# A change to a kernel

A Trainium2 kernel in raw Bass. Each change is traced through the code before it is run; then its result is given, and at the end why.

## The inputs

From the reference program:

~~~python
D_MODEL = 1024
BATCH = 1
SEQ = 256
DEPTH = 2
HEAD_DIM = 64
ROPE_THETA = 10000.0
NORM_EPS = 1e-6
A_HEADS = 8
IDX_HEADS = 4
IDX_DIM = 64
IDX_TOPK_MAX = 256
B_HEADS = 8
B_KV_HEADS = 2
WINDOW = 128
C_HEADS = 8
MOBA_BLOCK = 256
MOBA_TOPK = 3
C_Q_CHUNK = 64
Q_BLOCK = 128
N_BRANCH = 3
BRANCH_WIDTH = 8 * HEAD_DIM
D_FF = 4 * D_MODEL
IN_SIZES = (
    A_HEADS * HEAD_DIM, HEAD_DIM, HEAD_DIM,
    IDX_HEADS * IDX_DIM, IDX_DIM, IDX_HEADS,
    B_HEADS * HEAD_DIM, B_KV_HEADS * HEAD_DIM, B_KV_HEADS * HEAD_DIM,
    C_HEADS * HEAD_DIM, C_HEADS * HEAD_DIM, C_HEADS * HEAD_DIM,
    N_BRANCH * D_MODEL,
)
N_IN = sum(IN_SIZES)
kernel_name = 'hybrid_dsa_swa_moba_gated_block'
_drawn_inputs = setup_inputs
def setup_inputs(seed: int = 0) -> dict:
    key = jax.random.key(seed)
    ks = jax.random.split(key, 10)
    f32 = jnp.float32
    x = jax.random.normal(ks[0], (BATCH, SEQ, D_MODEL), f32)
    norm1 = 1.0 + 0.01 * jax.random.normal(ks[1], (DEPTH, D_MODEL), f32)
    w_in = jax.random.normal(ks[2], (DEPTH, D_MODEL, N_IN), f32) * D_MODEL ** -0.5
    sinks = 0.5 * jax.random.normal(ks[3], (DEPTH, B_HEADS), f32)
    w_branch = jax.random.normal(ks[4], (DEPTH, N_BRANCH, BRANCH_WIDTH, D_MODEL), f32) * BRANCH_WIDTH ** -0.5
    w_out = jax.random.normal(ks[5], (DEPTH, D_MODEL, D_MODEL), f32) * D_MODEL ** -0.5
    norm2 = 1.0 + 0.01 * jax.random.normal(ks[6], (DEPTH, D_MODEL), f32)
    w_ff1 = jax.random.normal(ks[7], (DEPTH, D_MODEL, D_FF), f32) * D_MODEL ** -0.5
    w_ff2 = jax.random.normal(ks[8], (DEPTH, D_FF, D_MODEL), f32) * D_FF ** -0.5
    norm_f = 1.0 + 0.01 * jax.random.normal(ks[9], (D_MODEL,), f32)
    return {'x': x, 'norm1': norm1, 'w_in': w_in, 'sinks': sinks, 'w_branch': w_branch,
            'w_out': w_out, 'norm2': norm2, 'w_ff1': w_ff1, 'w_ff2': w_ff2, 'norm_f': norm_f}
def setup_inputs(seed=0):
    import zlib
    import numpy as np
    out = dict(_drawn_inputs(seed))
    spreads = {}
    factors = {'norm1': 3.817, 'sinks': 6.477, 'norm2': 4.346, 'norm_f': 5.637}
    for name, (base, spread) in spreads.items():
        noise = np.random.default_rng([zlib.crc32(name.encode()), seed]).standard_normal(out[name].shape)
        drawn = base * np.exp(spread * noise) if base else spread * noise
        out[name] = __import__('jax').numpy.asarray(drawn.astype(out[name].dtype))
    for name, factor in factors.items():
        out[name] = (out[name] * factor).astype(out[name].dtype)
    return out
~~~

## The kernel

This version passes the check below. Parts that the changes do not touch are left out, as marked.

~~~python
from contextlib import ExitStack
import concourse.bass as bass
from concourse import mybir
F32 = mybir.dt.float32
F32R = mybir.dt.float32r
BF16 = mybir.dt.bfloat16
ALU = mybir.AluOpType
ACT = mybir.ActivationFunctionType
AX = mybir.AxisListType
P = 128
SEQ = 256
MT = SEQ // P
D = 1024
KT = D // P
HD = 64
DFF = 4096
LAYERS = 2
EPS = 1e-6
QKV = 3268
GATES = 3 * D
N_IN = QKV + GATES
CW = 512
KU = 4
SHORT = QKV % CW
CHUNKS = 1 + N_IN // CW
QKV_CHUNKS = 1 + QKV // CW
RING = 4
RAW = 2
FFC = DFF // CW
K_STRAIGHT = 10
K_GATES = 2 * QKV_CHUNKS
# ... lines 32 to 41 stand in the diff
C_Q, C_K, C_V = 1732, 2244, 2756
SCALE = HD ** -0.5
IDX_SCALE = (64 ** -0.5) * (4 ** -0.5)
TOPK = SEQ // 4
ROUNDS = TOPK // 8
TAKEN = -3.0e38
MASKED = -1.0e30
# ... lines 49 to 52 left out
BRANCH_INDEX = {"a": 0, "b": 1, "c": 2}
# ... lines 54 to 78 left out
def program(nc, x, norm1, w_in, sinks, w_branch, w_out, norm2, w_ff1, w_ff2, norm_f, rope, masks,
            identity, out):
    win_v = w_in.rearrange("l (k p) n -> p (l k) n", p=P)
    wbr_v = w_branch.rearrange("l b (k p) n -> p (l b k) n", p=P)
    wout_v = w_out.rearrange("l (k p) n -> p (l k) n", p=P)
    wup_v = w_ff1.rearrange("l (k p) n -> p (l k) n", p=P)
    wdown_v = w_ff2.rearrange("l (k p) n -> p (l k) n", p=P)
    x_v = x.rearrange("b (m p) d -> p (b m) d", p=P)
    out_v = out.rearrange("b (m p) d -> p (b m) d", p=P)
    with ExitStack() as ctx:
        def sb(name, shape, dt=F32):
            return ctx.enter_context(nc.sbuf_tensor(name, shape, dt))
        def sem(name):
            return ctx.enter_context(nc.semaphore(name))
        bank = [ctx.enter_context(nc.psum_tensor(f"bank{i}", [P, 512], F32)) for i in range(8)]
        raw = sb("raw", [P, RAW, KU, CW])
        w_hi = sb("w_hi", [P, RING, KU, CW], F32R)
        w_lo = sb("w_lo", [P, RING, KU, CW], F32R)
        xs = sb("xs", [P, MT, D])
        h_hi = sb("h_hi", [P, KT, SEQ], F32R)
# ... lines 99 to 106 stand in the diff
        gate_flat = gate[:, :, :].rearrange("p m n -> p (m n)")
        rt1 = gate_flat[:, 0:1280]
        rt2 = gate_flat[:, 1280:2560]
        relu_dots = gate_flat[:, 2560:2560 + 4 * 384].rearrange("p (h n) -> p h n", h=4)
        score = gate_flat[:, 5632:6016]
        picked = gate_flat[:, 5120:5504]
        up_relu = gate_flat[:, 0:1024].rearrange("p (m n) -> p m n", m=MT)
# ... lines 114 to 119 stand in the diff
        k_pair = sb("k_pair", [P, 4, MT, P])
        prob = sb("prob", [P, 2, 768])
        part = prob[:, :, :].rearrange("p a n -> p (a n)")[:, 0:1024].rearrange("p (m n) -> p m n", m=MT)
        prob_t = sb("prob_t", [P, 768])
        o_sb = sb("o_sb", [P, 2, 2, P])
        rope_sb = sb("rope_sb", [P, MT, 2, HD])
        causal_f = sb("causal_f", [P, 384])
        mask_b = sb("mask_b", [P, 3, 384], BF16)
        table_out = sb("table_out", [P, 1])
        causal_bias = sb("causal_bias", [P, 384])
        ident = sb("ident", [P, P])
        ident_neg = sb("ident_neg", [P, P], BF16)
        zeros = sb("zeros", [P, CW], BF16)
        top8 = sb("top8", [P, 2, 8])
# ... lines 134 to 141 stand in the diff
        row_max = sb("row_max", [P, 2, 4])
        neg_max = sb("neg_max", [P, 2, 4])
        row_sum = sb("row_sum", [P, 2, 4])
        sink_arg = sb("sink_arg", [P, 2, 4])
        sink_exp = sb("sink_exp", [P, 2, 4])
        row_inv = sb("row_inv", [P, 2, 4])
        raw_in = [sem(f"raw_in{i}") for i in range(RAW)]
        x_in = [sem(f"x_in{c}") for c in range(2)]
        ident_in, const_in, small_in, out_sent, gf_in = (sem(n) for n in (
            "ident_in", "const_in", "small_in", "out_sent", "gf_in"))
        hi_ready = sem("hi_ready")
        lo_ready = sem("lo_ready")
        mm_done = sem("mm_done")
        x_ready = sem("x_ready")
        const_ready = sem("const_ready")
        consts_set = sem("consts_set")
# ... lines 158 to 160 left out
        half_lo = sem("half_lo")
        ssq_ready = sem("ssq_ready")
        rstd_ready = sem("rstd_ready")
# ... lines 164 to 181 left out
        relu_ready = sem("relu_ready")
        sq_ready = sem("sq_ready")
        act_t = sem("act_t")
        act_t_hi = sem("act_t_hi")
# ... lines 186 to 192 stand in the diff
            return l * (2 * CHUNKS) + (n + 1)
        def unit_no(l, k, it=None):
            n = l * UNITS + k
            return n if it is None else n + it * RING
        def half_no(l, k, m, it=None):
            n = l * (2 * UNITS) + (2 * k + m + 1 + 2 * RING)
            return n if it is None else n + it * (2 * RING)
        class Count:
            def __init__(self, per_layer):
                self.per_layer, self.n = per_layer, 0
            def one_more(self):
                self.n += 1
# ... lines 205 to 226 stand in the diff
                        col = i * (2 * CW) + (SHORT + (j // 2) * CW)
                        load(l, 2 + j, win_v[:, bass.ds(l * KT + (j % 2) * KU, KU), bass.ds(col, CW)], it=i)
                for r in range(6):
                    c, b = r // 3, BRANCH_INDEX[BRANCHES[r % 3]]
                    load(l, K_BRANCH + r, wbr_v[:, bass.ds(l * 12 + b * KU, KU), c * CW:(c + 1) * CW])
                for r in range(4):
                    load(l, K_OUT + r, wout_v[:, bass.ds(l * KT + (r // 2) * KU, KU),
                                              (r % 2) * CW:(r % 2 + 1) * CW])
                for r in range(2):
# ... lines 236 to 255 stand in the diff
            act.dma_start(ident[:, :], identity).then_inc(ident_in, 16)
# ... lines 257 to 264 stand in the diff
                    n = n + it * (RING // RAW)
                act.wait_ge(raw_in[k % RAW], n * 16)
                act.wait_ge(mm_done, half_no(l, k - RING, 1, it))
                act.activation(w_hi[:, k % RING, :, 0:width], raw[:, k % RAW, :, 0:width],
                               ACT.Copy).then_inc(hi_ready, 1)
            def half_high(l, group, c, gains):
                for b in range(2):
                    act.wait_ge(half_t, l * 12 + (4 * group + 2 * c + b + 1))
                    src = bank[(6, 4)[c] + b]
                    kt = 4 * c + 2 * b
                    if gains is None:
                        act.activation(h_hi[:, kt:kt + 2, :], src[:, :].rearrange("p (a n) -> p a n", a=2),
                                       ACT.Copy, scale=0.5).then_inc(half_hi, 1)
                    else:
                        act.activation(h_hi[:, kt, :], src[:, 0:SEQ], ACT.Identity, bias=0.0,
                                       scale=gain[:, gains, kt:kt + 1])
# ... lines 281 to 290 stand in the diff
                if e < QKV_CHUNKS:
                    if e == 0:
                        dst, src = proj[:, m, 0:SHORT], src[:, 0:SHORT]
                    else:
                        lo = SHORT + (e - 1) * CW
                        dst = proj[:, m, lo:lo + CW]
                        src = src[:, :]
                    act.activation(dst, src, ACT.Identity, bias=0.0,
                                   scale=rstd[:, m:m + 1]).then_inc(proj_ready, 1)
                else:
                    g = e - QKV_CHUNKS
                    act.activation(gate[:, m, g * CW:(g + 1) * CW], src[:, :], ACT.Tanh, bias=0.0,
                                   scale=rstd_half[:, m:m + 1]).then_inc(proj_ready, 1)
            def take_t(l, kind, step):
# ... lines 305 to 311 left out
                else:
                    b, p = STEPS[step]
                    act.activation(br_hi[:, 4 * BRANCH_INDEX[b] + p, :], src, ACT.Copy).then_inc(t_taken, 1)
            def exponentials(l, s):
# ... lines 316 to 323 left out
                for n in range(4):
                    lo, w = (0, 256) if n < 2 else (256, 128)
                    act.activation(prob[:, par, 384 * (n % 2) + lo:384 * (n % 2) + lo + w],
                                   bank[2 + n % 2][:, lo:lo + w], ACT.Exp, bias=neg_max[:, par, n:n + 1],
                                   scale=SCALE, accum_out=row_sum[:, par, n:n + 1]).then_inc(exp_done, 1)
                if STEPS[s][0] == "b":
                    act.wait_ge(sink_arg_ready, l * 4 + (s - 2) + 1)
                    act.activation(sink_exp[:, par, :], sink_arg[:, par, :], ACT.Exp).then_inc(sink_exp_ready, 1)
# ... lines 332 to 347 stand in the diff
            with act.Fori(0, LAYERS) as l:
                high(l, 0, width=SHORT)
                act.wait_ge(small_in, l * 48 + 48)
                half_high(l, 0, 0, 0)
                high(l, 1, width=SHORT)
                half_high(l, 0, 1, 0)
                high(l, 2)
                sum_squares(l, 0)
                high(l, 3)
                act.wait_ge(rstd_ready, l * 2 + 1)
                for m in range(MT):
                    take_proj(l, 0, 1, m)
                with act.Fori(0, 2) as i:
                    for j in range(2):
                        high(l, 4 + 2 * j, it=i)
                        high(l, 5 + 2 * j, it=i)
                        for m in range(MT):
                            act.wait_ge(mm_done, half_no(l, 3 + 2 * j, m, i))
                            act.activation(proj[:, m, bass.ds(i * (2 * CW) + (SHORT + j * CW), CW)],
                                           bank[2 * (1 - j) + m][:, :], ACT.Identity, bias=0.0,
                                           scale=rstd[:, m:m + 1]).then_inc(proj_ready, 1)
                for u in range(K_OUT - K_STRAIGHT):
# ... lines 370 to 377 left out
                    last = k < K_BRANCH and k % 2 == 1
# ... lines 379 to 394 left out
                high(l, K_OUT + 2)
                high(l, K_OUT + 3)
                half_high(l, 1, 1, None)
                high(l, K_OUT + 4)
                high(l, K_OUT + 5)
# ... lines 400 to 418 stand in the diff
            for c in range(2):
                dve.wait_ge(x_in[c], 16)
                dve.sem_inc(x_ready, 2)
            def low(l, k, it=None, width=CW):
                dve.wait_ge(hi_ready, unit_no(l, k, it) + 1)
                dve.tensor_tensor(w_lo[:, k % RING, :, 0:width], raw[:, k % RAW, :, 0:width],
                                  w_hi[:, k % RING, :, 0:width].bitcast(F32),
                                  ALU.subtract).then_inc(lo_ready, 1)
            def half_low(l, group, c, gains):
                for b in range(2):
                    dve.wait_ge(half_hi, l * 12 + (4 * group + 2 * c + b + 1))
                    src = bank[(6, 4)[c] + b]
                    kt = 4 * c + 2 * b
                    if gains is None:
                        dve.scalar_tensor_tensor(
                            h_lo[:, kt:kt + 2, :], src[:, :].rearrange("p (a n) -> p a n", a=2), 0.5,
                            h_hi[:, kt:kt + 2, :].bitcast(F32), ALU.mult, ALU.subtract).then_inc(half_lo, 1)
                        continue
                    for a in range(2):
                        ins = dve.scalar_tensor_tensor(
# ... lines 439 to 445 stand in the diff
                    dve.tensor_tensor(cols, cols, bank[banks + m][:, :], ALU.add).then_inc(x_ready, 1)
            def maxima(l, own, s):
                par, b = s % 2, STEPS[s][0]
                dve.wait_ge(s_done, l * 2 * NS + 2 * s + 2)
# ... lines 450 to 453 left out
                dve.wait_ge(dve_step, own.value(l))
                if b != "b":
                    dve.tensor_scalar(neg_max[:, par, :], row_max[:, par, :], -SCALE, None,
                                      ALU.mult).then_inc(neg_ready, 1)
# ... lines 458 to 460 left out
                dve.scalar_tensor_tensor(
                    neg_max[:, par, :].rearrange("p (m h) -> p m h", m=2),
                    row_max[:, par, :].rearrange("p (m h) -> p m h", m=2), -SCALE, sk,
                    ALU.mult, ALU.min).then_inc(neg_ready, 1)
# ... lines 465 to 471 left out
            def inverse_sums(l, own, s):
                par = s % 2
                dve.wait_ge(exp_done, l * 4 * NS + 4 * s + 4)
                if STEPS[s][0] == "b":
                    dve.wait_ge(sink_exp_ready, l * 4 + (s - 2) + 1)
                    dve.tensor_tensor(row_sum[:, par, :], row_sum[:, par, :], sink_exp[:, par, :],
                                      ALU.add).then_inc(dve_step, own.one_more())
                    dve.wait_ge(dve_step, own.value(l))
                dve.reciprocal(row_inv[:, par, :], row_sum[:, par, :]).then_inc(dve_step, own.one_more())
                return own.n
            def normalise(l, own, s, n):
                par = s % 2
                dve.wait_ge(pv_done, l * NO + (s - 2) + 1)
                dve.wait_ge(dve_step, own.value(l, n))
                dve.tensor_tensor(
                    o_sb[:, par, :, :].rearrange("p m (h d) -> p (m h) d", h=2),
                    bank[7][:, 0:256].rearrange("p (a d) -> p a d", a=4),
                    row_inv[:, par, :].unsqueeze(2).to_broadcast([P, 4, HD]), ALU.mult).then_inc(o_ready, 1)
            def out_low(l, s):
# ... lines 491 to 493 left out
                kt = 4 * BRANCH_INDEX[b] + p
                dve.tensor_tensor(br_lo[:, kt, :], bank[6][:, 0:SEQ], br_hi[:, kt, :].bitcast(F32),
                                  ALU.subtract).then_inc(ot_lo, 1)
            def index_scores(l, own, s):
                dve.wait_ge(exp_done, l * 4 * NS + 4 * s + 4)
                for j in range(2):
                    h = 2 * s + j
                    for m, lo, w in ((1, 0, 256), (0, 256, 128)):
                        cols = score[:, lo:lo + w]
                        wt = proj[:, m, I_W + h:I_W + h + 1]
                        if h == 0:
                            dve.tensor_scalar(cols, relu_dots[:, h, lo:lo + w], wt, None,
                                              ALU.mult).then_inc(dve_step, own.one_more())
                        else:
                            dve.wait_ge(dve_step, own.value(l, own.n - 1))
                            dve.scalar_tensor_tensor(cols, relu_dots[:, h, lo:lo + w], wt, cols, ALU.mult,
                                                     ALU.add).then_inc(dve_step, own.one_more())
            def settled(l, own):
                dve.wait_ge(dve_step, own.value(l))
# ... lines 513 to 522 left out
            with dve.Fori(0, LAYERS) as l:
# ... lines 524 to 530 left out
                dve.tensor_scalar(sink_neg[:, :], sink_raw[:, :], -1.0, None,
                                  ALU.mult).then_inc(dve_step, own.one_more())
                low(l, 3)
                with dve.Fori(0, 2) as i:
                    for j in range(RING):
                        low(l, 4 + j, it=i)
                inverse = {}
                for u in range(K_OUT - K_STRAIGHT):
                    k = K_STRAIGHT + u
                    if 3 <= u <= NS:
                        maxima(l, own, u - 1)
                    low(l, k + 2)
# ... lines 543 to 549 stand in the diff
                        dve.wait_ge(dve_step, own.value(l))
                        dve.sem_inc(chosen, 1)
                    if 4 <= u <= NS + 1:
# ... lines 553 to 556 left out
                    if u == FIRST_A:
                        dve.wait_ge(dve_step, own.value(l))
                        dve.scalar_tensor_tensor(mask_b[:, 2, :], picked[:, :], TAKEN, causal_f[:, :],
                                                 ALU.is_gt, ALU.add).then_inc(chosen, 1)
# ... lines 561 to 564 left out
                    if k >= K_BRANCH:
                        r = k - K_BRANCH
                        c, b = r // 3, BRANCH_INDEX[BRANCHES[r % 3]]
                        for m in range(MT):
# ... lines 569 to 575 left out
                            dve.scalar_tensor_tensor(dst, gate[:, m, b * D + c * CW:b * D + (c + 1) * CW], 1.0,
                                                     bank[2 * (r % 2) + m][:, :], ALU.add,
                                                     ALU.mult).then_inc(part_ready, 1)
                    if k == K_BRANCH + 4:
                        half_low(l, 1, 0, None)
                assert own.n == DVE_PER_LAYER, (own.n, DVE_PER_LAYER)
                low(l, K_OUT + 2)
                low(l, K_OUT + 3)
                half_low(l, 1, 1, None)
                low(l, K_OUT + 4)
                add_to_x(l, 0, K_OUT + 2, 0)
                low(l, K_OUT + 5)
# ... lines 588 to 633 stand in the diff
                inverse_rms(l * 2 + 1, lambda n: l * POOL_PER_LAYER + n)
                for n, (col, heads, chunks, shared) in enumerate(sections):
                    if n:
# ... lines 637 to 639 left out
                    t1 = rt1[:, 0:2 * heads * HD].rearrange("p (m h d) -> p m h d", m=MT, d=HD)
# ... lines 641 to 647 left out
                    pool.tensor_tensor(t2[:, :, :, half:HD], v[:, :, :, 0:half],
                                       sn[:, :, :, half:HD].to_broadcast([P, MT, heads, half]),
                                       ALU.mult).then_inc(pool_step, 1)
                    pool.wait_ge(pool_step, l * POOL_PER_LAYER + (3 + n + 1))
# ... lines 652 to 656 left out
                    pool.tensor_tensor(v, t1, t2, ALU.add).then_inc(rope_done, 1)
                for r in range(6):
# ... lines 659 to 661 left out
                    for m in range(MT):
# ... lines 663 to 665 left out
                        cols = merged[:, m, c * CW:(c + 1) * CW]
                        pool.tensor_tensor(cols, cols, part[:, m, :], ALU.add).then_inc(part_added, 1)
                inverse_rms(l * 2 + 2, lambda n: l * POOL_PER_LAYER + (8 + n))
                def square(chunk, first=False):
                    for m in range(MT):
                        pool.wait_ge(relu_ready, l * 2 * FFC + chunk * 2 + m + 1)
                        if not first:
                            pool.wait_ge(act_t, l * 2 * FFC + chunk * 2)
# ... lines 674 to 694 stand in the diff
                                pauses[n // 4]()
                            n += 1
                            ins = pe.matmul(bank[banks + m][:, 0:width], a[:, kt, rows],
                                            w[:, slot, kt, 0:width],
                                            start=first and kt == 0 and p == 0,
                                            stop=last and kt == KU - 1 and p == 2)
                    ins.then_inc(mm_done, 1)
            def rows_of(t, n):
                return t[:, KU * n:KU * (n + 1), :]
            def transpose_half(l, group, c, src):
                for b in range(2):
                    for a in range(2):
                        for m in range(MT):
                            kt = 4 * c + 2 * b + a
# ... lines 709 to 736 left out
            def scores(l, s):
# ... lines 738 to 742 left out
                    pe.wait_ge(exp_done, l * 4 * NS + 4 * s)
                if s == FIRST_A:
                    pe.wait_ge(chosen, l * 2 + 2)
# ... lines 746 to 752 stand in the diff
                for m, keys, lo in ((1, 256, 0), (0, 128, 256)):
                    for j in range(2):
                        rows = slice(HD * j, HD * j + HD)
# ... lines 756 to 787 left out
            with pe.Fori(0, LAYERS) as l:
                pe.wait_ge(x_ready, l * 8 + 2)
                transpose_half(l, 0, 0, xs)
                for r in range(2):
                    pauses = {}
                    if r == 0:
                        def x_half():
# ... lines 795 to 803 stand in the diff
                        def free(m, j=j):
                            if j == 0:
                                pe.wait_ge(proj_ready, proj_no(l, 0) + i * 4)
                            if j == 2:
                                pe.wait_ge(proj_ready, proj_no(l, m + 1) + i * 4)
                        unit(l, 2 + j, rows_of(h_hi, j % 2), rows_of(h_lo, j % 2), banks, j % 2 == 0, j % 2 == 1,
                             it=i, free=free)
                for u in range(K_OUT - K_STRAIGHT):
                    k = K_STRAIGHT + u
                    pauses = {}
# ... lines 814 to 824 left out
                    if k < K_BRANCH:
                        e, r = k // 2, k % 2
                        def free(m):
                            if r == 0:
                                pe.wait_ge(proj_ready, proj_no(l, 2 * (e - 1) + m + 1))
# ... lines 830 to 840 left out
                    def free(m):
                        if r >= 2:
                            pe.wait_ge(part_ready, l * 12 + 2 * (r - 2) + m + 1)
                    if r == 4:
                        def merged_half():
                            pe.wait_ge(part_added, l * 8 + 4)
                            transpose_half(l, 1, 0, merged)
                        pauses[3] = merged_half
                    unit(l, k, rows_of(br_hi, b), rows_of(br_lo, b), 2 * (r % 2), True, True, free=free,
# ... lines 850 to 864 stand in the diff
                            transpose_half(l, 2, 0, xs)
                        pauses[2] = x_half
# ... lines 867 to 892 stand in the diff
                                kt = 2 * b + a
# ... lines 894 to 914 stand in the diff
    angle = np.arange(SEQ, dtype=np.float32)[:, None] * inv.astype(np.float32)[None, :]
    c, s = np.cos(angle), np.sin(angle)
# ... lines 917 to 923 stand in the diff
    for at, m, keys in ((0, 1, 256), (256, 0, 128)):
# ... lines 925 to 931 stand in the diff
    from concourse.bass_utils import run_bass_kernel_spmd
    def features_on_rows(a):
        return a.reshape(LAYERS, KT, P).transpose(2, 0, 1).reshape(P, LAYERS * KT)
# ... lines 935 to 945 left out
~~~

## The check

Each version is built for the chip and then run in the instruction-level simulator with its race detector on. The run must end, and the outputs must be finite and agree with the reference within bounds. A version can fail by a data race, a semaphore race, a deadlock, NaN or inf, wrong values, a read of memory that it has not written, or a refusal by the build. The simulator fills memory that was never written with NaN and refuses most reads of bytes that still belong to an earlier tile.

## Change 1, to the kernel above

~~~diff
--- before.py
+++ after.py
@@ -32,10 +32,12 @@
 K_BRANCH = K_GATES + 2 * (GATES // CW)
 K_OUT = K_BRANCH + 6
 K_UP0 = K_OUT + 4
-K_LOOP = K_UP0 + 2
-K_DOWN7 = K_LOOP + 4 * (FFC - 1)
+K_UP1 = K_UP0 + 2
+K_LOOP = K_UP1 + RING
+MLP_ROUNDS = (FFC - 2) // 2
+K_DOWN7 = K_UP1 + RING * (FFC - 1)
 UNITS = K_DOWN7 + 2
-assert UNITS % RING == 0 and (K_LOOP - 2) % RING == 0
+assert UNITS % RING == 0 and FFC % 2 == 0 and K_DOWN7 == K_LOOP + 2 * RING * MLP_ROUNDS
 A_Q, A_K, A_V = 0, 512, 576
 I_Q, I_K, I_W = 640, 896, 960
 B_Q, B_K, B_V = 964, 1476, 1604
@@ -99,8 +101,8 @@
         h_lo = sb("h_lo", [P, KT, SEQ], F32R)
         br_hi = sb("br_hi", [P, 12, SEQ], F32R)
         br_lo = sb("br_lo", [P, 12, SEQ], F32R)
-        act_hi = br_hi[:, 0:KU, :]
-        act_lo = br_lo[:, 0:KU, :]
+        act_hi = [br_hi[:, KU * n:KU * (n + 1), :] for n in range(2)]
+        act_lo = [br_lo[:, KU * n:KU * (n + 1), :] for n in range(2)]
         proj = sb("proj", [P, MT, QKV])
         merged = proj[:, :, 0:D]
         gate = sb("gate", [P, MT, GATES])
@@ -114,6 +116,7 @@
         up_sq = gate_flat[:, 1024:2048].rearrange("p (m n) -> p m n", m=MT)
         squares = gate_flat[:, 2048:4096].rearrange("p (m n) -> p m n", m=MT)
         gain_f = gate_flat[:, 4096:5120]
+        mask_f = gate_flat[:, 4096:4864].rearrange("p (a n) -> p a n", a=2)
         normed = gate_flat[:, 0:2048].rearrange("p (m n) -> p m n", m=MT)
         q_t = sb("q_t", [P, 2, SEQ])
         k_t = sb("k_t", [P, 2, SEQ])
@@ -134,8 +137,8 @@
         gain = sb("gain", [P, 2, KT])
         sink_neg = sb("sink_neg", [P, 8])
         sink_raw = sb("sink_raw", [P, 8])
-        consts = sb("consts", [P, 4, 2])
-        ssq = sb("ssq", [P, MT])
+        consts = sb("consts", [P, 3, MT])
+        ssq = sb("ssq", [P, 2, MT])
         var = sb("var", [P, 2, MT])
         rstd = sb("rstd", [P, MT])
         rstd_half = sb("rstd_half", [P, MT])
@@ -186,7 +189,8 @@
         act_t_lo = sem("act_t_lo")
         dve_step = sem("dve_step")
         pool_step = sem("pool_step")
-        y_ready = sem("y_ready")
+        gained = [sem(f"gained{c}") for c in range(2)]
+        y_ready = [sem(f"y_ready{m}") for m in range(MT)]
         table_ready = sem("table_ready")
         wait_passed = sem("wait_passed")
         def proj_no(l, n):
@@ -205,22 +209,23 @@
                 return 1
             def value(self, l, n=None):
                 return l * self.per_layer + (self.n if n is None else n)
+        CONSTS = 4
         DVE_PER_LAYER = 1 + 2 * 4 + 1 + 4 * ROUNDS + 4 * NO + 4 + NO
         POOL_PER_LAYER = 2 * 3 + 5
         block = ctx.enter_context(nc.Block())
         @block.sync
         def _(sp):
             sp.sem_inc(lo_ready, RAW)
-            for c in range(2):
-                sp.dma_start(xs[:, :, c * CW:(c + 1) * CW], x_v[:, :, c * CW:(c + 1) * CW]).then_inc(x_in[c], 16)
+            sp.dma_start(xs[:, :, 0:CW], x_v[:, :, 0:CW]).then_inc(x_in[0], 16)
             def load(l, k, source, it=None, width=CW):
                 sp.wait_ge(lo_ready, unit_no(l, k, it) + 1)
                 sp.dma_start(raw[:, k % RAW, :, 0:width], source).then_inc(raw_in[k % RAW], 16)
             with sp.Fori(0, LAYERS) as l:
-                load(l, 0, win_v[:, bass.ds(l * KT, KU), 0:SHORT], width=SHORT)
+                sp.wait_ge(lo_ready, unit_no(l, 0) + 1)
                 sp.dma_start(gain[:, 0, :], norm1[:, bass.ds(l * KT, KT)]).then_inc(small_in, 16)
                 sp.dma_start(gain[:, 1, :], norm2[:, bass.ds(l * KT, KT)]).then_inc(small_in, 16)
                 sp.dma_start(sink_raw[:, :], sinks[bass.ds(l, 1), :].to_broadcast([P, 8])).then_inc(small_in, 16)
+                load(l, 0, win_v[:, bass.ds(l * KT, KU), 0:SHORT], width=SHORT)
                 load(l, 1, win_v[:, bass.ds(l * KT + KU, KU), 0:SHORT], width=SHORT)
                 with sp.Fori(0, (K_BRANCH - 2) // RING) as i:
                     for j in range(RING):
@@ -236,20 +241,21 @@
                     load(l, K_UP0 + r, wup_v[:, bass.ds(l * KT + r * KU, KU), 0:CW])
                 with sp.Fori(0, FFC - 1) as i:
                     for r in range(2):
-                        load(l, K_LOOP + r, wup_v[:, bass.ds(l * KT + r * KU, KU), bass.ds((i + 1) * CW, CW)],
+                        load(l, K_UP1 + r, wup_v[:, bass.ds(l * KT + r * KU, KU), bass.ds((i + 1) * CW, CW)],
                              it=i)
                     for r in range(2):
-                        load(l, K_LOOP + 2 + r, wdown_v[:, bass.ds(l * (DFF // P) + i * KU, KU),
+                        load(l, K_UP1 + 2 + r, wdown_v[:, bass.ds(l * (DFF // P) + i * KU, KU),
                                                         r * CW:(r + 1) * CW], it=i)
                 for r in range(2):
                     load(l, K_DOWN7 + r, wdown_v[:, bass.ds(l * (DFF // P) + (FFC - 1) * KU, KU),
                                                  r * CW:(r + 1) * CW])
             sp.wait_ge(act_t, 2 * FFC * LAYERS)
             sp.dma_start(gain_f, norm_f.rearrange("(o n) -> o n", o=1).to_broadcast([P, D])).then_inc(gf_in, 16)
-            for m in range(MT):
-                sp.wait_ge(y_ready, m + 1)
-                sp.dma_start(out_v[:, m, :], normed[:, m, :]).then_inc(out_sent, 16)
-            sp.wait_ge(out_sent, 16 * MT)
+            for c in range(2):
+                sp.wait_ge(y_ready[0], c + 1)
+                sp.dma_start(out_v[:, 0, c * CW:(c + 1) * CW],
+                             normed[:, 0, c * CW:(c + 1) * CW]).then_inc(out_sent, 16)
+            sp.wait_ge(out_sent, 16 * 2 * MT)
         @block.scalar
         def _(act):
             act.sem_inc(proj_ready, 1)
@@ -257,8 +263,9 @@
             act.wait_ge(zero_ready, 1)
             act.activation(table_out[:, :], zeros[:, 0:1], ACT.Exp).then_inc(table_ready, 1)
             act.wait_ge(raw_in[0], 16)
+            act.dma_start(xs[:, :, CW:D], x_v[:, :, CW:D]).then_inc(x_in[1], 16)
             act.dma_start(rope_sb[:, :, :, :], rope).then_inc(const_in, 16)
-            act.dma_start(mask_b[:, 0:2, :], masks).then_inc(const_in, 16)
+            act.dma_start(mask_f, masks).then_inc(const_in, 16)
             def high(l, k, it=None, width=CW):
                 n = l * (UNITS // RAW) + (k // RAW + 1)
                 if it is not None:
@@ -281,10 +288,11 @@
                         act.activation(h_hi[:, kt + 1, :], src[:, SEQ:512], ACT.Identity, bias=0.0,
                                        scale=gain[:, gains, kt + 1:kt + 2]).then_inc(half_hi, 1)
             def sum_squares(l, which):
-                act.wait_ge(x_ready, l * 8 + 4 * (which + 1))
-                for m in range(MT):
-                    act.activation(squares[:, m, :], xs[:, m, :], ACT.Square,
-                                   accum_out=ssq[:, m:m + 1]).then_inc(ssq_ready, 1)
+                for c in range(2):
+                    act.wait_ge(x_ready, l * 8 + 4 * which + 2 * c + 2)
+                    for m in range(MT):
+                        act.activation(squares[:, m, c * CW:(c + 1) * CW], xs[:, m, c * CW:(c + 1) * CW],
+                                       ACT.Square, scale=D ** -0.5, accum_out=ssq[:, c, m:m + 1]).then_inc(ssq_ready, 1)
             def take_proj(l, e, k, m, it=None):
                 act.wait_ge(mm_done, half_no(l, k, m, it))
                 src = bank[(2 * (e % 2) if e < 5 else 0) + m]
@@ -332,16 +340,16 @@
             def take_probs(l, s):
                 act.wait_ge(pt_done, l * 2 * NO + 2 * (s - 2) + 1)
                 act.activation(prob_t[:, 0:512], bank[4][:, :], ACT.Copy).then_inc(pt1_taken, 1)
-            def hidden_high(l, it):
+            def hidden_high(l, chunk, parity):
                 for b in range(2):
-                    act.wait_ge(act_t, l * 2 * FFC + it * 2 + b + 1)
-                    act.activation(act_hi[:, 2 * b:2 * b + 2, :],
+                    act.wait_ge(act_t, l * 2 * FFC + chunk * 2 + b + 1)
+                    act.activation(act_hi[parity][:, 2 * b:2 * b + 2, :],
                                    bank[6 + b][:, :].rearrange("p (a n) -> p a n", a=2),
                                    ACT.Copy).then_inc(act_t_hi, 1)
-            def take_up(l, k, it, chunk):
+            def take_up(l, k, chunk, it=None, first_chunk=False):
                 for m in range(MT):
                     act.wait_ge(mm_done, half_no(l, k + 1, m, it))
-                    if it is not None:
+                    if not first_chunk:
                         act.wait_ge(sq_ready, l * 2 * FFC + chunk * 2)
                     act.activation(up_relu[:, m, :], bank[m][:, :], ACT.Relu,
                                    scale=rstd[:, m:m + 1]).then_inc(relu_ready, 1)
@@ -400,19 +408,34 @@
                 half_high(l, 2, 0, 1)
                 half_high(l, 2, 1, 1)
                 sum_squares(l, 1)
-                high(l, K_LOOP)
-                high(l, K_LOOP + 1)
+                high(l, K_UP1)
+                high(l, K_UP1 + 1)
                 act.wait_ge(rstd_ready, l * 2 + 2)
-                take_up(l, K_UP0, None, 0)
-                hidden_high(l, 0)
-                with act.Fori(0, FFC - 1) as i:
-                    high(l, K_LOOP + 2, it=i)
-                    high(l, K_LOOP + 3, it=i)
-                    take_up(l, K_LOOP, i, i + 1)
-                    high(l, K_LOOP + 4, it=i)
-                    high(l, K_LOOP + 5, it=i)
-                    hidden_high(l, i + 1)
+                take_up(l, K_UP0, 0, first_chunk=True)
+                high(l, K_UP1 + 2)
+                hidden_high(l, 0, 0)
+                high(l, K_UP1 + 3)
+                take_up(l, K_UP1, 1)
+                high(l, K_UP1 + 4)
+                hidden_high(l, 1, 1)
+                high(l, K_UP1 + 5)
+                with act.Fori(0, MLP_ROUNDS) as i:
+                    for a in range(2):
+                        k = K_LOOP + RING * a
+                        high(l, k + 2, it=i * 2)
+                        high(l, k + 3, it=i * 2)
+                        take_up(l, k, i * 2 + (2 + a), it=i * 2)
+                        high(l, k + 4, it=i * 2)
+                        hidden_high(l, i * 2 + (2 + a), a)
+                        high(l, k + 5, it=i * 2)
             sum_squares(LAYERS - 1, 2)
+            act.wait_ge(rstd_ready, 2 * LAYERS + 1)
+            for c in range(2):
+                act.wait_ge(gained[c], MT)
+                cols = normed[:, 1, c * CW:(c + 1) * CW]
+                act.activation(cols, cols, ACT.Identity, bias=0.0, scale=rstd[:, 1:2]).then_inc(y_ready[1], 1)
+                act.wait_ge(y_ready[1], c + 1)
+                act.dma_start(out_v[:, 1, c * CW:(c + 1) * CW], cols).then_inc(out_sent, 16)
         @block.vector
         def _(dve):
             dve.memset(zeros[:, :], 0.0).then_inc(zero_ready, 1)
@@ -439,7 +462,7 @@
                             h_lo[:, kt + a, :], src[:, a * SEQ:(a + 1) * SEQ], gain[:, gains, kt + a:kt + a + 1],
                             h_hi[:, kt + a, :].bitcast(F32), ALU.mult, ALU.subtract)
                     ins.then_inc(half_lo, 1)
-            def add_to_x(l, c, k, banks, count=None):
+            def add_to_x(l, c, k, banks):
                 for m in range(MT):
                     dve.wait_ge(mm_done, half_no(l, k, m))
                     cols = xs[:, m, c * CW:(c + 1) * CW]
@@ -543,7 +566,7 @@
                     if 1 <= u <= 2:
                         index_scores(l, own, u - 1)
                     if u == 2:
-                        dve.wait_ge(const_ready, 3)
+                        dve.wait_ge(const_ready, CONSTS)
                         dve.wait_ge(dve_step, own.value(l))
                         dve.scalar_tensor_tensor(picked[:, :], score[:, :], IDX_SCALE, causal_bias[:, :],
                                                  ALU.mult, ALU.add).then_inc(dve_step, own.one_more())
@@ -588,46 +611,61 @@
                 half_low(l, 2, 0, 1)
                 add_to_x(l, 1, K_OUT + 3, 2)
                 half_low(l, 2, 1, 1)
-                low(l, K_LOOP)
-                low(l, K_LOOP + 1)
-                def hidden_low(chunk):
+                def hidden_low(chunk, parity):
                     for b in range(2):
                         dve.wait_ge(act_t_hi, l * 2 * FFC + chunk * 2 + b + 1)
-                        dve.tensor_tensor(act_lo[:, 2 * b:2 * b + 2, :],
+                        dve.tensor_tensor(act_lo[parity][:, 2 * b:2 * b + 2, :],
                                           bank[6 + b][:, :].rearrange("p (a n) -> p a n", a=2),
-                                          act_hi[:, 2 * b:2 * b + 2, :].bitcast(F32),
+                                          act_hi[parity][:, 2 * b:2 * b + 2, :].bitcast(F32),
                                           ALU.subtract).then_inc(act_t_lo, 1)
-                hidden_low(0)
-                with dve.Fori(0, FFC - 1) as i:
-                    for j in range(RING):
-                        low(l, K_LOOP + 2 + j, it=i)
-                    hidden_low(i + 1)
+                for j in range(3):
+                    low(l, K_UP1 + j)
+                hidden_low(0, 0)
+                low(l, K_UP1 + 3)
+                low(l, K_UP1 + 4)
+                hidden_low(1, 1)
+                low(l, K_UP1 + 5)
+                with dve.Fori(0, MLP_ROUNDS) as i:
+                    for a in range(2):
+                        for j in range(3):
+                            low(l, K_LOOP + RING * a + 2 + j, it=i * 2)
+                        hidden_low(i * 2 + (2 + a), a)
+                        low(l, K_LOOP + RING * a + 5, it=i * 2)
                 add_to_x(l, 0, K_DOWN7, 2)
                 add_to_x(l, 1, K_DOWN7 + 1, 4)
-            dve.wait_ge(rstd_ready, 2 * LAYERS + 1)
             dve.wait_ge(gf_in, 16)
             for m in range(MT):
-                dve.scalar_tensor_tensor(normed[:, m, :], xs[:, m, :], rstd[:, m:m + 1], gain_f,
-                                         ALU.mult, ALU.mult).then_inc(y_ready, 1)
+                dve.tensor_tensor(normed[:, m, CW:D], xs[:, m, CW:D], gain_f[:, CW:D],
+                                  ALU.mult).then_inc(gained[1], 1)
+            dve.wait_ge(rstd_ready, 2 * LAYERS + 1)
+            for c in range(2):
+                dve.wait_ge(gained[c], 1)
+                cols = normed[:, 0, c * CW:(c + 1) * CW]
+                dve.tensor_scalar(cols, cols, rstd[:, 0:1], None, ALU.mult).then_inc(y_ready[0], 1)
         @block.gpsimd
         def _(pool):
-            for n, value in enumerate((1.0 / D, EPS, -0.5, 0.5)):
+            for n, value in enumerate((-0.5, 0.5, EPS)):
                 pool.memset(consts[:, n, :], value).then_inc(consts_set, 1)
-            pool.wait_ge(consts_set, 4)
+            pool.wait_ge(consts_set, 3)
             pool.wait_ge(ident_in, 16)
             pool.tensor_scalar(ident_neg[:, :], ident[:, :], MASKED, None, ALU.mult).then_inc(const_ready, 1)
             pool.wait_ge(const_in, 32)
-            pool.tensor_copy(causal_f[:, :], mask_b[:, 0, :]).then_inc(const_ready, 1)
-            pool.tensor_scalar(causal_bias[:, :], mask_b[:, 0, :], MASKED, None, ALU.mult).then_inc(const_ready, 1)
-            def inverse_rms(count, done):
-                pool.wait_ge(ssq_ready, count * 2)
-                pool.tensor_tensor(var[:, 0, :], ssq[:, :], consts[:, 0, :], ALU.mult).then_inc(pool_step, 1)
+            pool.tensor_copy(mask_b[:, 0:2, :], mask_f).then_inc(const_ready, 1)
+            pool.tensor_copy(causal_f[:, :], mask_f[:, 0, :]).then_inc(const_ready, 1)
+            pool.tensor_scalar(causal_bias[:, :], mask_f[:, 0, :], MASKED, None, ALU.mult).then_inc(const_ready, 1)
+            def inverse_rms(count, done, final=False):
+                pool.wait_ge(ssq_ready, count * 4)
+                pool.tensor_tensor(var[:, 0, :], ssq[:, 0, :], ssq[:, 1, :], ALU.add).then_inc(pool_step, 1)
                 pool.wait_ge(pool_step, done(1))
-                pool.tensor_tensor(var[:, 1, :], var[:, 0, :], consts[:, 1, :], ALU.add).then_inc(pool_step, 1)
+                pool.tensor_tensor(var[:, 1, :], var[:, 0, :], consts[:, 2, :], ALU.add).then_inc(pool_step, 1)
                 pool.wait_ge(pool_step, done(2))
-                pool.tensor_tensor(rstd[:, :], var[:, 1, :], consts[:, 2, :], ALU.pow).then_inc(pool_step, 1)
+                power = pool.tensor_tensor(rstd[:, :], var[:, 1, :], consts[:, 0, :], ALU.pow)
+                if final:
+                    power.then_inc(rstd_ready, 1)
+                    return
+                power.then_inc(pool_step, 1)
                 pool.wait_ge(pool_step, done(3))
-                pool.tensor_tensor(rstd_half[:, :], rstd[:, :], consts[:, 3, :], ALU.mult).then_inc(rstd_ready, 1)
+                pool.tensor_tensor(rstd_half[:, :], rstd[:, :], consts[:, 1, :], ALU.mult).then_inc(rstd_ready, 1)
             sections = ((A_Q, 9, 2, ((8, 0),)), (I_Q, 5, 3, ((4, 1),)), (B_Q, 10, 4, ((8, 2), (9, 3))),
                         (C_Q, 8, 5, ()), (C_K, 8, 6, ()))
             with pool.Fori(0, LAYERS) as l:
@@ -674,21 +712,30 @@
                         pool.tensor_tensor(up_sq[:, m, :], up_relu[:, m, :], up_relu[:, m, :],
                                            ALU.mult).then_inc(sq_ready, 1)
                 square(0, first=True)
-                with pool.Fori(0, FFC - 1) as i:
-                    square(i + 1)
-            inverse_rms(2 * LAYERS + 1, lambda n: LAYERS * POOL_PER_LAYER + n)
+                square(1)
+                with pool.Fori(0, MLP_ROUNDS) as i:
+                    for a in range(2):
+                        square(i * 2 + (2 + a))
+            pool.wait_ge(gf_in, 16)
+            pool.wait_ge(x_ready, LAYERS * 8 + 2)
+            for m in range(MT):
+                pool.tensor_tensor(normed[:, m, 0:CW], xs[:, m, 0:CW], gain_f[:, 0:CW],
+                                   ALU.mult).then_inc(gained[0], 1)
+            inverse_rms(2 * LAYERS + 1, lambda n: LAYERS * POOL_PER_LAYER + n, final=True)
         @block.tensor
         def _(pe):
             pe.wait_ge(ident_in, 16)
             pe.sem_inc(mm_done, 2 * RING)
             def unit(l, k, left_hi, left_lo, banks, first, last, it=None, width=CW, free=None, pauses=None,
-                     start_flag=None):
+                     left=None):
                 slot, n = k % RING, 0
                 pe.wait_ge(lo_ready, unit_no(l, k, it) + 1 + RAW)
                 for m in range(MT):
                     if free:
                         free(m)
                     for kt in range(KU):
+                        if left and m == 0 and kt % 2 == 0:
+                            left(kt // 2)
                         rows = slice(m * P, (m + 1) * P)
                         for p, (a, w) in enumerate(((left_hi, w_hi), (left_hi, w_lo), (left_lo, w_hi))):
                             if pauses and n % 4 == 0 and n // 4 in pauses:
@@ -746,7 +793,7 @@
                 kb = k_t[:, KEY_JOB[s] % 2, :]
                 if b != "i":
                     if s == 2:
-                        pe.wait_ge(const_ready, 3)
+                        pe.wait_ge(const_ready, CONSTS)
                     for j in range(2):
                         pe.matmul(bank[2 + j][:, 0:384], ident_neg[:, :],
                                   mask_b[:, {"c": 0, "b": 1, "a": 2}[b], :], start=True, stop=False)
@@ -795,9 +842,10 @@
                             pe.wait_ge(x_ready, l * 8 + 4)
                             transpose_half(l, 0, 1, xs)
                         pauses[4] = x_half
-                    pe.wait_ge(half_lo, l * 12 + 2 * r + 2)
+                    def left(b):
+                        pe.wait_ge(half_lo, l * 12 + 2 * r + b + 1)
                     unit(l, r, rows_of(h_hi, r), rows_of(h_lo, r), 0, r == 0, r == 1, width=SHORT,
-                         pauses=pauses)
+                         pauses=pauses, left=left)
                 with pe.Fori(0, 2) as i:
                     for j in range(RING):
                         banks = 2 - 2 * (j // 2)
@@ -850,15 +898,11 @@
                          pauses=pauses)
                 for r in range(4):
                     pauses = {}
-                    if r == 0:
-                        pe.wait_ge(half_lo, l * 12 + 6)
                     if r == 1:
                         def merged_half():
                             pe.wait_ge(part_added, l * 8 + 8)
                             transpose_half(l, 1, 1, merged)
                         pauses[2] = merged_half
-                    if r == 2:
-                        pe.wait_ge(half_lo, l * 12 + 8)
                     if r == 3:
                         def x_half():
                             pe.wait_ge(x_ready, l * 8 + 6)
@@ -867,26 +911,31 @@
                     def free(m):
                         if r < 2:
                             pe.wait_ge(part_ready, l * 12 + 8 + 2 * r + m + 1)
+                    def left(b):
+                        if r % 2 == 0:
+                            pe.wait_ge(half_lo, l * 12 + 4 + r + b + 1)
                     unit(l, K_OUT + r, rows_of(h_hi, r // 2), rows_of(h_lo, r // 2), 2 * (r % 2), r < 2, r >= 2,
-                         free=free, pauses=pauses)
-                def up(k, it=None, chunk=None):
+                         free=free, pauses=pauses, left=left)
+                def up(k, chunk, it=None, pause=None, first_chunk=False):
                     for r in range(2):
-                        def free(m):
-                            if r == 0 and chunk is not None:
-                                pe.wait_ge(relu_ready, l * 2 * FFC + chunk * 2)
                         pauses = {}
-                        if r == 0 and chunk is None:
+                        if first_chunk and r == 0:
                             def x_half():
                                 pe.wait_ge(x_ready, l * 8 + 8)
                                 transpose_half(l, 2, 1, xs)
                             pauses[3] = x_half
-                        if chunk is None:
-                            pe.wait_ge(half_lo, l * 12 + 10 + 2 * r)
+                        if r == 1 and pause:
+                            pauses[0] = pause
+                        def free(m):
+                            if r == 0 and not first_chunk:
+                                pe.wait_ge(relu_ready, l * 2 * FFC + chunk * 2)
+                        def left(b):
+                            if first_chunk:
+                                pe.wait_ge(half_lo, l * 12 + 8 + 2 * r + b + 1)
                         unit(l, k + r, rows_of(h_hi, r), rows_of(h_lo, r), 0, r == 0, r == 1, it=it, free=free,
-                             pauses=pauses)
+                             pauses=pauses, left=left)
                 def transpose_hidden(chunk):
-                    for m in range(MT):
-                        pe.wait_ge(sq_ready, l * 2 * FFC + chunk * 2 + 2)
+                    pe.wait_ge(sq_ready, l * 2 * FFC + chunk * 2 + 2)
                     for b in range(2):
                         for a in range(2):
                             for m in range(MT):
@@ -894,21 +943,28 @@
                                 ins = pe.transpose(bank[6 + b][:, a * SEQ + m * P:a * SEQ + (m + 1) * P],
                                                    up_sq[:, m, kt * P:(kt + 1) * P], ident[:, :])
                         ins.then_inc(act_t, 1)
-                def down(k, chunk, last, it=None):
-                    pe.wait_ge(act_t_lo, l * 2 * FFC + chunk * 2 + 2)
+                def down(k, chunk, parity, it=None, last=False):
                     for r in range(2):
-                        unit(l, k + r, act_hi, act_lo, 2 + 2 * r, False, last, it=it)
-                up(K_UP0)
+                        def left(b):
+                            if r == 0:
+                                pe.wait_ge(act_t_lo, l * 2 * FFC + chunk * 2 + b + 1)
+                        pauses = {}
+                        if r == 1 and not last:
+                            pauses[0] = lambda: transpose_hidden(chunk + 1)
+                        unit(l, k + r, act_hi[parity], act_lo[parity], 2 + 2 * r, False, last, it=it,
+                             pauses=pauses, left=left)
+                up(K_UP0, 0, first_chunk=True)
                 pe.wait_ge(zero_ready, 1)
-                pe.wait_ge(const_ready, 3)
+                pe.wait_ge(const_ready, CONSTS)
                 for n in range(2, 6):
                     pe.matmul(bank[n][:, :], ident_neg[:, :], zeros[:, :], start=True, stop=False)
-                transpose_hidden(0)
-                with pe.Fori(0, FFC - 1) as i:
-                    up(K_LOOP, it=i, chunk=i + 1)
-                    down(K_LOOP + 2, i, False, it=i)
-                    transpose_hidden(i + 1)
-                down(K_DOWN7, FFC - 1, True)
+                up(K_UP1, 1, pause=lambda: transpose_hidden(0))
+                down(K_UP1 + 2, 0, 0)
+                with pe.Fori(0, MLP_ROUNDS) as i:
+                    for a in range(2):
+                        up(K_LOOP + RING * a, i * 2 + (2 + a), it=i * 2)
+                        down(K_LOOP + RING * a + 2, i * 2 + (1 + a), 1 - a, it=i * 2)
+                down(K_DOWN7, FFC - 1, (FFC - 1) % 2, last=True)
 def rotation_table():
     import numpy as np
     inv = 1.0 / (np.float32(10000.0) ** (np.arange(0, HD, 2, dtype=np.float32) / np.float32(HD)))
@@ -917,7 +973,6 @@
     table = np.stack([np.concatenate([c, c], 1), np.concatenate([-s, s], 1)], 1)
     return np.ascontiguousarray(table.reshape(MT, P, 2, HD).transpose(1, 0, 2, 3).astype(np.float32))
 def mask_table():
-    import ml_dtypes
     import numpy as np
     row, key = np.arange(P)[:, None], np.arange(SEQ)[None, :]
     table = np.zeros((P, 2, 384), np.float32)
@@ -925,7 +980,7 @@
         diff = (row + m * P) - key[:, :keys]
         table[:, 0, at:at + keys] = diff < 0
         table[:, 1, at:at + keys] = (diff < 0) | (diff >= 128)
-    return table.astype(ml_dtypes.bfloat16)
+    return table
 def kernel(x, norm1, w_in, sinks, w_branch, w_out, norm2, w_ff1, w_ff2, norm_f):
     import numpy as np
     import concourse.bacc as bacc
~~~

### Trace

1. Hunks, in order.
- Constants: `K_UP1`, `K_LOOP = K_UP1 + RING`, `MLP_ROUNDS`, the assert.
- `act_hi`/`act_lo`: two parities inside `br_hi`/`br_lo`.
- `mask_f`: gate_flat 4096:4864.
- `consts` becomes three rows and `ssq` becomes [P,2,MT].
- Semaphores `gained[2]` and `y_ready[MT]`; `CONSTS = 4`.
- SP: loads only half 0 of `xs`, gains before load 0, new output DMAs.
- ACT: `xs` half 1, float mask DMA, split `sum_squares`, new MLP order, final scaling.
- DVE: `CONSTS`, parity in `hidden_low`, new MLP order, final gain multiply with the `rstd_ready` wait moved later.
- Pool: masks cast on chip, `inverse_rms` rewritten, half of the final gain multiply.
- PE: `left` waits, `up`/`down`/`transpose_hidden` pipelined.
- Host: masks stay float32.

2. Do the unit numbers still fit? `QKV_CHUNKS` is 7 and K_GATES is 14, so K_BRANCH = 26, K_OUT = 32, K_UP0 = 36, K_UP1 = 38, K_LOOP = 42, MLP_ROUNDS = 3, K_DOWN7 = 66 and UNITS = 68. 68 % 4 = 0, FFC % 2 = 0 and 42 + 24 = 66, so the assert holds. `it=i * 2` moves unit numbers by 8 a trip and the raw count by 4, which matches two groups of four units.

3. Startup: can the moved `xs` DMA stall? ACT waits `raw_in[0]` at 16, from load 0, which needs `lo_ready` ≥ 1; `sp.sem_inc(lo_ready, RAW)` gives 2. The gain DMAs precede it without needing ACT. In layer 1 their wait is `lo_ready` ≥ 69, so 67 lows are done, later than every gain use of layer 0. No stall.

4. Is `mask_f` overwritten before Pool reads it? Flat 4096:4864 is gate[:, 1, 1024:1792], written by `take_proj` with g = 2 or 3, units 18 to 21. `squares` ends at 4096 and `picked` begins at 5120. PE passes `pe.wait_ge(const_ready, CONSTS)` at s == 2, and those gate units' `mm_done` carries that order if s = 2 is issued before unit 18; the call line of `scores` is left out. DVE's u == 2 wait is also 4. Pool's increments are `ident_neg`, `mask_b`, `causal_f`, `causal_bias`, four in all. GpSimd casts from SBUF to SBUF, which is legal. The declaration of the `masks` tensor is not printed.

5. Norm: `scale=D ** -0.5` inside Square makes each accumulation a mean share; Pool adds the two chunks, then `consts[:, 2, :]` = EPS, then power with -0.5 at row 0. Four `ssq_ready` increments per norm meet `count * 4`. `rstd_half` uses row 1 = 0.5. For the last norm, count = 5 waits for 20, and `rstd_ready` reaches 2*2 + 1 = 5. The values agree.

6. PE `left`: at m = 0, kt 0 and 2 wait for pair b. The first units wait 1, 2 then 3, 4; K_OUT r = 0 waits 5, 6 and r = 2 waits 7, 8; first `up` waits 9, 10 then 11, 12. Each matches `half_low` group and chunk counts, and odd r follows in PE order.

7. MLP opening. Does ACT wait on something behind itself? `take_up(K_UP0, 0)` precedes `high(K_UP1 + 2)`, then `hidden_high(0, 0)` waits for `transpose_hidden(0)`, which is the pause at n = 0 of unit 39. Unit 39 needs lo 39, and DVE lows 38, 39, 40 precede `hidden_low(0, 0)`. Next `high(41)` needs unit 37 done; `take_up(K_UP1, 1)` needs unit 39. `high(42)` needs unit 38. `hidden_high(1, 1)` needs the pause in unit 41, whose lo 41 DVE has produced after `hidden_low(0, 0)`. No cycle appears.

8. Middle and last trips. At i = 1, a = 0, k = 50 and chunk is 4: highs 52, 53, `take_up` of chunk 4, high 54, `hidden_high(4, 0)`, high 55. PE runs up 50, 51, down 52, 53 for chunk 3, parity 1, with `transpose_hidden(4)` at the start of 53. At i = 2, a = 1, k = 62: high(67) is K_DOWN7 + 1, and down for chunk 6 transposes chunk 7. The final down uses parity 1. Nothing is skipped.

9. Are banks 6 and 7 or a parity buffer overwritten early? `transpose_hidden(chunk + 1)` is issued after unit r = 0 of the same down waited for both `act_t_lo` increments of `chunk`, so DVE's reads are finished. `act_hi[0]` for chunk 2 is written after `act_t` of chunk 2, issued in PE order after both downs of chunk 0. The Trainium skill's TensorE page says matmuls complete in program order, so that overwrite is safe. For the transposed source, `square` waits `act_t` at chunk*2.

10. Tail, Pool side. `x_ready` is 4 initially plus 8 a layer. Pool waits 18, which is met by layer 1's `add_to_x(l, 0, K_DOWN7, 2)` at 4 + 8 + 4 + 2. Pool then reads `xs[:, m, 0:CW]`; that half is complete, and the old `up_relu`/`up_sq` users are ordered through `mm_done`.

11. Tail, DVE side. The last DVE writes of the layer loop are `add_to_x(l, 1, K_DOWN7 + 1, 4)`, into `xs[:, m, 512:1024]`, which only increment `x_ready` to 19 and 20. Next comes `dve.wait_ge(gf_in, 16)`, then `dve.tensor_tensor(normed[:, m, CW:D], xs[:, m, CW:D], ...)`, reading exactly those bytes. Is the read ordered after the writes? Previously `dve.wait_ge(rstd_ready, 2 * LAYERS + 1)` stood first; it followed Pool, which followed ACT's `sum_squares`, which waited `x_ready` 20. That wait now stands after these reads.

12. Does `gf_in` replace it? SP starts that DMA after `act_t` reaches 32, which PE's last hidden transpose gives, before unit 66's final product. It may land long before either add. `mm_done` orders the adds after PE, not the reads after the adds. No wait on `x_ready` is printed here.

13. Does queue order cover it? The Trainium skill's Vector page warns that the pipeline flush does not make a same-engine read-after-write safe, and says a semaphore is needed; it adds that one intervening op removed the staleness measured. Here the write of m = 0 is followed by the write of m = 1 before its read, and the m = 1 write by the m = 0 read, so the chip might return fresh data. No semaphore edge exists, though, and the detector judges edges. The printed code guards such dependences elsewhere, as with `dve.wait_ge(gained[c], 1)` on DVE's own `gained[1]`. The loop exit is only a branch, handled by the sequencer, and no printed line shows it draining.

14. The remaining tail: `gained[0]` reaches 2 from Pool in order, ACT waits for 2, and DVE needs only m = 0. `y_ready[1]` guards ACT's DMAs. Four output DMAs give `out_sent` 64. These close.

15. Forecast: the pipelined MLP closes on its waits. The fault expected first is the unordered DVE read of `xs[:, m, CW:D]` after `add_to_x`, reported as a data race on every schedule; the numbers themselves would probably be right.

Verdict before the run: it fails with a data race (chance of passing: 17 in 100).

### Result

The version failed with a data race.

~~~text
RaceCondition: Single-core race (core 0)
READ(xs) without proper synchronization with prior op WRITE(xs) which is DVE instruction #566, but this READ is only synchronized with DVE instructions through #563.
Prior Instruction I-2326 : DVE TensorTensor wait:S[mm_done]>=R[DVE_tmp_2323] out=[dt.float32@xs_set+512:[[2048, 128], [1, 512]]] in=[dt.float32@xs_set+512:[[2048, 128], [1, 512]], dt.float32@bank4_set:[[512, 128], [1, 512]]] op=AluOpType.add  update:S[x_ready]++1
Current Instruction I-2334 : DVE TensorTensor wait:S[gf_in]>=16 out=[dt.float32@gate_set+512:[[6144, 128], [1, 512]]] in=[dt.float32@xs_set+512:[[2048, 128], [1, 512]], dt.float32@gate_set+4608:[[6144, 128], [1, 512]]] op=AluOpType.mult  update:S[gained1]++1
~~~

## Trying a fix

Step 11 found it. WRITE I-2326 (#566) is `add_to_x`'s m = 0 add from bank4, and READ I-2334, waiting only on `gf_in`, multiplies that half and is synchronized through #563. `x_ready` at `LAYERS * 8 + 4` = 20 supplies the edge for both m.

~~~diff
--- before.py
+++ after.py
@@ -634,4 +634,5 @@
                 add_to_x(l, 0, K_DOWN7, 2)
                 add_to_x(l, 1, K_DOWN7 + 1, 4)
+            dve.wait_ge(x_ready, LAYERS * 8 + 4)
             dve.wait_ge(gf_in, 16)
             for m in range(MT):
~~~

The four adds of layer 1's tail bring `x_ready` to 20, its final value, and all precede the wait in DVE order, so it orders both reads and cannot stall. The later `rstd_ready` wait stays where the change put it. The remaining risk is a second fault in the new tail; recounting `gained`, `y_ready`, `rstd_ready` and the four `out_sent` increments shows none, so a pass is likely. Chance of passing: 90 in 100.

The patched version passed the check.

The run confirms that the race is gone and that no second fault was hidden behind it in the simulator; the patched version was not run on a chip. The patch cures the fault and keeps the change's early gain multiply. The m = 0 read now also waits for the m = 1 add. A wait for `LAYERS * 8 + 3 + m` inside the loop would order each read after its own add alone; that form was not run.

## Why change 1 failed

A vector instruction that reads what an earlier one on the same queue wrote needs a wait that follows the write's completion, or an explicit drain between the two. The checker enforces this, and the Trainium skill's Vector page supports it: the pipeline drain does not make such a read safe. Before the change, `dve.wait_ge(rstd_ready, 2 * LAYERS + 1)` gave that order through `ssq_ready`. With one intervening op between each add and its read, harm on a chip is unsettled; not run.

The trace in hindsight. The forecast was right, by the true cause. Steps 11 and 12 decided it, and they hold. The message settles step 13's doubt about queue order for the checker; the chip stays open. Recounted: `x_ready` 18 and 20, `ssq_ready` 20, `act_t` 32, `out_sent` 64, K_DOWN7 = 66. Step 4 rested partly on the left-out call of `scores` and the unprinted declaration of `masks`; the patched version's pass settles both for the simulator. Step 15's remark that the numbers would probably be right was a guess: the failing version was not run past the race.

To carry over. When a change moves a wait below some instructions, list what it ordered for each of them, earlier writes of the same engine included, and check that each order that is still needed comes from a remaining wait.
